# A change to a kernel

A Trainium2 kernel in raw Bass. Each change is traced through the code before it is run; then its result is given, and at the end why.

## The inputs

From the reference program:

~~~python
D_MODEL = 1024
BATCH = 1
SEQ = 256
DEPTH = 1
CHUNK = 64
LEFT_CHUNKS = 8
BAND = LEFT_CHUNKS + 1
N_HEADS = 16
HEAD_DIM = 64
D_ATTN = N_HEADS * HEAD_DIM
MAX_REL = 128
D_RNN = D_MODEL
N_RG_BLOCKS = 16
RG_BLOCK = D_RNN // N_RG_BLOCKS
CONV_W = 4
RG_C = 8.0
D_FF = ((8 * D_MODEL // 3 + 255) // 256) * 256
IN_COLS = 3 * D_ATTN + 2 * D_RNN + 2 * D_MODEL
EPS = 1e-6
NEG_INF = -1e30
DEPTH_2 = 2
N_MIXERS = 2
DN_HEADS = 8
DN_HEAD_DIM = 128
DN_DIM = DN_HEADS * DN_HEAD_DIM
DN_CONV = 4
DN_CHUNK = 64
DN_IN = 4 * DN_DIM + 2 * DN_HEADS
MB_HEADS = 8
MB_HEAD_DIM = D_MODEL // MB_HEADS
MB_DIM = MB_HEADS * MB_HEAD_DIM
MB_BLOCK = 256
MB_TOPK = 3
MB_QCHUNK = 16
D_FF_2 = 4 * D_MODEL
RMS_EPS = 1e-6
N_DN_LAYERS = (DEPTH_2 + 1) // 2
N_MB_LAYERS = DEPTH_2 // 2
_drawn_inputs = setup_inputs
def setup_inputs(seed=0):
    out = dict(first_inputs(seed))
    for name, value in second_inputs(seed + 1).items():
        if name != "x":
            out[name + "_2"] = value
    return out
def setup_inputs(seed=0):
    import zlib
    import numpy as np
    out = dict(_drawn_inputs(seed))
    spreads = {}
    factors = {'b_merge': 32.961,
     'conv_b': 2.708,
     'b_rg_r': 59.542,
     'b_rg_i': 39.567,
     'mix_norm_g_2': 2.701,
     'dn_out_norm_g_2': 5.394,
     'final_norm_g_2': 7.711,
     'mlp_norm_g_2': 8.0}
    for name, (base, spread) in spreads.items():
        noise = np.random.default_rng([zlib.crc32(name.encode()), seed]).standard_normal(out[name].shape)
        drawn = base * np.exp(spread * noise) if base else spread * noise
        out[name] = __import__('jax').numpy.asarray(drawn.astype(out[name].dtype))
    for name, factor in factors.items():
        out[name] = (out[name] * factor).astype(out[name].dtype)
    return out
~~~

## The kernel

This version passes the check below. Parts that the changes do not touch are left out, as marked.

~~~python
from contextlib import ExitStack
import concourse.bass as bass
from concourse import mybir
F32 = mybir.dt.float32
F32R = mybir.dt.float32r
ALU = mybir.AluOpType
ACT = mybir.ActivationFunctionType
AX_X = mybir.AxisListType.X
P = 128
D = 1024
TOK = 256
KB = D // P
TT = TOK // P
SLOTS = 3
CW = 2048
NCOL = CW // KB
KROWS = CW // D
FF1 = 2816
FF2 = 4096
# ... lines 20 to 26 stand in the diff
]
TOTAL = sum(n for _, n in SEGMENTS)
VECTORS = [
    ("norm_mix_g", 8), ("b_merge", 16), ("conv_w", 32), ("conv_b", 8), ("b_rg_r", 8),
    ("b_rg_i", 8), ("rg_lambda", 8), ("norm_ffn_g", 8), ("final_norm_g", 8),
# ... lines 32 to 37 left out
        self.name, self.first, self.n = name, first, n
# ... lines 39 to 44 left out
class Step:
    def __init__(self, seg, j, i):
        self.seg, self.j, self.i = seg, j, i
        self.base = seg.first + j
        self.slot = self.base % SLOTS
    def _plus(self, n, per):
        return n if self.i is None else self.i * per + n
    @property
    def rel(self):
        return self._plus(self.j, SLOTS)
    def rel_at(self, off):
        return self._plus(self.j + off, SLOTS)
    def count(self, off=0):
        return self._plus(self.base + 1 + off, SLOTS)
    def local(self, off=0, per=1):
        return self._plus((self.j + 1) * per + off, SLOTS * per)
    def uses(self, ahead=0, per=1):
        return self._plus(((self.base + ahead) // SLOTS + 1) * per, per)
def steps(eng, seg, body, head=0, tail=0):
    for j in range(head):
        body(Step(seg, j, None))
    turns = (seg.n - head - tail) // SLOTS
    at = head
    if turns >= 2:
        with eng.Fori(0, turns, 1) as i:
            for j in range(SLOTS):
                body(Step(seg, head + j, i))
        at += turns * SLOTS
    for j in range(at, seg.n):
        body(Step(seg, j, None))
class Chain:
    def __init__(self, sem):
        self.sem, self.n = sem, 0
    def __call__(self, ins):
        self.n += 1
        ins.then_inc(self.sem, 1)
        return self.n
    def wait(self, eng, n=None):
        eng.wait_ge(self.sem, self.n if n is None else n)
def build(nc, a):
    seg = plan()
    K1 = 1024
    base = -(-nc.sbuf_base // 64) * 64
    def sb(name, shape, dt, kib):
        return nc.alloc_sbuf_tensor_at(name, shape, dt, offset=base + int(kib * K1) // 32 * 32)
    RC = sb("RC", [P, 4], F32, 111.3)
# ... lines 91 to 93 left out
    Z = 111.75
# ... lines 95 to 97 left out
    H = sb("H", [P, KB, TOK], F32, 72)
    XH = sb("XH", [P, KB, TOK], F32R, 80)
    XL = sb("XL", [P, KB, TOK], F32R, 88)
# ... lines 101 to 107 stand in the diff
    TAP = sb("TAP", [P, 1, TOK], F32, 107)
    RSTD = sb("RSTD", [P, TOK], F32, 108)
    WBA = sb("WBA", [P, KB, 16], F32, 109)
    EPSC = sb("EPSC", [P, 1], F32, 109.5)
    SP8 = sb("SP8", [P, 8], F32, 109.6)
    NSP8 = sb("NSP8", [P, 8], F32, 109.7)
# ... lines 114 to 118 left out
    SMALL = sb("SMALL", [P, 6, 16], F32, 110.3)
# ... lines 120 to 122 left out
    BETA = sb("BETA", [P, 16], F32, 111)
    BEG = sb("BEG", [P, 8], F32, 111.1)
    LAST = sb("LAST", [P, 8], F32, 111.2)
# ... lines 126 to 145 stand in the diff
    HL = sb("HL", [P, 32, TOK], F32R, Z + 32)
    SG = sb("SG", [P, SLOTS, 512], F32, Z + 64)
# ... lines 148 to 175 left out
    ext_dram = nc.dram_tensor("bias_rows", [16, 384], F32, kind="Internal").ap()
    vec_at, at = {}, 0
    for name, n in VECTORS:
        vec_at[name] = at
        at += n
    def vec(name, j):
        return VEC[:, bass.ds(j + vec_at[name], 1)]
    with ExitStack() as ctx:
        PS = ctx.enter_context(nc.psum_tensor("PS", [P, 8, 512], F32))
# ... lines 185 to 188 left out
        hi_done = sem("hi_done")
        lo_done = sem("lo_done")
# ... lines 191 to 197 stand in the diff
          dve pool sg_done hp_done hh_done hl_done tap0 tap1 tap2 tap3 tapped silu_done ba_done beta_done
          ey_done g_ready gc_sum gc_done sm_ready l2sq l2sum l2sd rnc unit_rows l2done b_done b_read dt_ready
# ... lines 200 to 203 left out
        s_ = type("Sems", (), s)
        block = ctx.enter_context(nc.Block())
        def cols(w, c0, n=NCOL):
            return w.rearrange("(k p) n -> p k n", p=P)[:, :, bass.ds(c0, n)]
# ... lines 208 to 215 stand in the diff
            if name == "mv":
                return cols(a["mb_w_in"], rel * NCOL + 2048)
            if name == "mq":
                return cols(a["mb_w_in"], (rel % 2) * D + (rel // 2) * NCOL)
            if name in ("u0", "u1"):
                return cols(a["mlp_w_up"][int(name[1])], rel * NCOL)
            if name in ("w0", "w1"):
                return rows(a["mlp_w_down"][int(name[1])], rel * KROWS)
# ... lines 224 to 227 left out
        def fetch(eng, st):
            if st.i is not None or st.base >= SLOTS:
                eng.wait_ge(lo_done, st.count(-SLOTS))
            name = st.seg.name
            k = KROWS if name in ("fo", "w0", "w1") else KB
            dst = RAW[:, st.slot, :].rearrange("p (k n) -> p k n", k=k)
            eng.dma_start(dst, source(name, st.rel)).then_inc(raw_in[st.slot], 16)
# ... lines 235 to 238 left out
        def split_hi(act, st, ahead="next"):
            n = ahead_of(st) if ahead == "next" else ahead
            if n is None:
                return
            k = slot_of(st, n)
            act.wait_ge(raw_in[k], st.uses(n, 16))
            if st.i is not None or st.base + n >= SLOTS:
                act.wait_ge(mm_done, st.count(n - SLOTS))
            act.activation(WH[:, k], RAW[:, k], ACT.Copy).then_inc(hi_done, 1)
        def split_lo(dve, st, ahead="next"):
            n = ahead_of(st) if ahead == "next" else ahead
            if n is None:
                return
            k = slot_of(st, n)
            dve.wait_ge(hi_done, st.count(n))
            dve.tensor_tensor(WL[:, k], RAW[:, k], WH[:, k].bitcast(F32), ALU.subtract).then_inc(lo_done, 1)
# ... lines 255 to 261 left out
        def multiply(pe, st, xh, xl, pieces=None, tokens_out=False, between=None):
            pe.wait_ge(lo_done, st.count())
            bank_free(pe, st)
            h = WH[:, st.slot].rearrange("p (k n) -> p k n", k=KB)
            l = WL[:, st.slot].rearrange("p (k n) -> p k n", k=KB)
            for b in range(2):
                if b and between:
                    between()
                out = PS[:, st.slot, b * TOK:(b + 1) * TOK]
                part = slice(b * P, b * P + P)
                for k in range(KB):
                    if pieces is not None and b == 0 and k % 2 == 0:
                        pe.wait_ge(pieces[0], pieces[1] + k // 2 + 1)
                    if tokens_out:
                        mm = product_t(pe, out, xh[:, k, part], xl[:, k, part], h[:, k], l[:, k], k == 0, k == KB - 1)
                    else:
                        mm = product(pe, out, h[:, k, part], l[:, k, part], xh[:, k], xl[:, k], k == 0, k == KB - 1)
            mm.then_inc(mm_done, 1)
# ... lines 280 to 283 left out
        def multiply_rows(pe, st, ready):
# ... lines 285 to 288 left out
            first = st.i is None and st.j == 0
# ... lines 290 to 308 left out
        FINAL = 6
# ... lines 310 to 331 left out
        def norm_high(act, m, p, squares=squares):
            wait_h(act, m, p)
            if m != FINAL:
                for j in (2 * p, 2 * p + 1):
                    ins = act.activation(XH[:, j], H[:, j], ACT.Copy, scale=weight(m, j))
# ... lines 337 to 339 left out
        def norm_low(dve, m, p):
            dve.wait_ge(s_.xh_ready, 4 * m + p + 1)
            for j in (2 * p, 2 * p + 1):
                ins = dve.scalar_tensor_tensor(out=XL[:, j], in0=H[:, j], scalar=weight(m, j), in1=XH[:, j].bitcast(F32),
# ... lines 344 to 371 left out
        def norm_root(act, m):
            act.wait_ge(s_.sum_done, m + 1)
            if m == 2:
                act.activation(SDC[:, 0:2], PS[:, 4, 0:4].rearrange("p (c x) -> p c x", x=2)[:, :, 0], ACT.Sqrt,
                               bias=EPSC[:], scale=1.0 / D).then_inc(s_.sd_done, 1)
                act.wait_ge(s_.second_in, 1)
                act.activation(SDC[:, 2:4], SDC[:, 2:4], ACT.Sqrt, bias=EPSC[:], scale=1.0 / D).then_inc(s_.sd_done, 1)
            elif m == FINAL:
                act.activation(RH[:], PS[:, 4, 0:TOK], ACT.Sqrt, bias=EPSC[:], scale=1.0 / D).then_inc(s_.sd_done, 1)
            else:
                act.activation(SDC[:, 0:2], PS[:, 4, 0:2], ACT.Sqrt, bias=EPSC[:], scale=1.0 / D).then_inc(s_.sd_done, 1)
# ... lines 383 to 392 left out
        def norm_scale(dve, ch, m):
# ... lines 394 to 412 left out
            ch.wait(dve)
            if m in (3, 5):
                ch(dve.tensor_tensor(RSTD[:], RSTD[:], RSTD[:], ALU.mult))
                ch.wait(dve)
        def by_rows(n):
            return RSTD[:, None, :].to_broadcast([P, n, TOK])
        def scale_rows(dve, sg, m):
            for b in range(4):
                if b < 3:
                    dve.wait_ge(s_.rows_done, 3 * h4_no[sg.name] - 2 + b)
                else:
                    dve.wait_ge(mm_done, sg.first + sg.n)
# ... lines 425 to 431 left out
        def add_rows(pool, sg):
            for b in range(4):
                pool.wait_ge(s_.rows_scaled, 4 * h4_no[sg.name] - 3 + b)
                hb = H[:, 2 * b:2 * b + 2, :]
                ins = pool.tensor_tensor(hb, hb, XN[:, 2 * b:2 * b + 2, :], ALU.add)
                if b < SLOTS:
                    ins.then_inc(freed[b], sum(1 for c in range(sg.first, sg.first + sg.n) if c % SLOTS == b))
                else:
                    ins.then_inc(s_.h4, 1)
        SCALE = {False: 64.0 ** -0.5, True: 128.0 ** -0.5}
        OUTB = (7, 3, 4, 7)
        def heads(n):
            for e in range(2):
                if n < 8:
                    rows_, j = slice(64 * e, 64 * e + 64), n
                    yield 2 * n + e, QK[rows_, j], QK[rows_, 8 + j], slice((2 * n + e) * 64, (2 * n + e) * 64 + 64), PS[rows_, 7, 0:TOK]
# ... lines 448 to 453 stand in the diff
                mm = pe.matmul(PS[:, 3 + e, P:384], q[:, P:TOK], k[:, 0:TOK], start=True, stop=True)
            mm.then_inc(s_.scored, 1)
        def attn_shift(dve, ch, n):
# ... lines 457 to 468 left out
            for e in range(2):
                for t, w in ((0, P), (1, TOK)):
                    ch.wait(dve, ch.n - 3)
                    ch(dve.tensor_reduce(out=NMX[:, 2 * e + t:2 * e + t + 1], in_=PR[:, e, P * t:P * t + w],
                                         axis=AX_X, op=ALU.max))
            ch.wait(dve)
            dve.tensor_scalar(NMX[:], NMX[:], -SCALE[True] if moba else -1.0, None, ALU.mult).then_inc(s_.shifted, 1)
        def attn_exp(act, n):
            act.wait_ge(s_.shifted, n + 1)
            for e in range(2):
                for t, w in ((0, P), (1, TOK)):
                    i = 2 * e + t
                    pr = PR[:, e, P * t:P * t + w]
                    act.activation(pr, pr, ACT.Exp, bias=NMX[:, i:i + 1], scale=SCALE[True] if n >= 8 else 1.0,
                                   accum_out=SUM[:, i:i + 1]).then_inc(s_.exped, 1)
        def attn_scale(dve, ch, n):
            dve.wait_ge(s_.exped, 4 * n + 4)
            ch(dve.reciprocal(RSUM[:], SUM[:]))
            ch.wait(dve)
            for e in range(2):
                for t, w in ((0, P), (1, TOK)):
                    pr = PR[:, e, P * t:P * t + w]
                    dve.tensor_scalar(pr, pr, RSUM[:, 2 * e + t:2 * e + t + 1], None, ALU.mult).then_inc(s_.scaled, 1)
        def attn_turn(pe, n):
            pe.wait_ge(s_.scaled, 4 * n + 4)
            if n:
                pe.wait_ge(s_.pt_ready, 2 * n)
            for e in range(2):
                for b in range(3):
                    mm = pe.transpose(PS[:, 5 + e, P * b:P * b + P], PR[:, e, P * b:P * b + P], IDENT[:])
            mm.then_inc(s_.turned, 1)
        def turned_to(n):
            return PT if n < 8 else PTM[:, n - 8]
        def attn_pt(act, n):
            act.wait_ge(s_.turned, n + 1)
            for e in range(2):
                act.activation(turned_to(n)[:, e], PS[:, 5 + e, 0:384], ACT.Copy).then_inc(s_.pt_ready, 1)
        def attn_pv(pe, n):
            pe.wait_ge(s_.pt_ready, 2 * n + 2)
            if n in (9, 10):
                pe.wait_ge(s_.shifted, 12)
            elif n:
# ... lines 511 to 519 stand in the diff
                return slice(n, n + 1), PS[:, 7, 0:TOK].rearrange("p (c t) -> p c t", c=1)
            return slice(2 * (n - 8), 2 * (n - 8) + 2), PS[:, OUTB[n - 8], :].rearrange("p (c t) -> p c t", c=2)
        def attn_oh(act, n):
            act.wait_ge(s_.pv_done, n + 1)
            b, ps = out_blocks(n)
            act.activation(OH[:, b], ps, ACT.Copy).then_inc(s_.oh_done, 1)
        def attn_ol(dve, n):
            dve.wait_ge(s_.oh_done, n + 1)
            b, ps = out_blocks(n)
            dve.tensor_tensor(OL[:, b], ps, OH[:, b].bitcast(F32), ALU.subtract).then_inc(s_.ol_done, 1)
# ... lines 530 to 532 left out
        def moba_step(t):
            return Step(seg["mq"], t, None) if t < 8 else Step(seg["mv"], t - 8, None)
        def two(ap):
            return ap.rearrange("p (c t) -> p c t", c=2)
        def bank(st):
            return two(PS[:, st.slot, :])
        @block.sync
        def _(sp):
# ... lines 541 to 547 stand in the diff
            sp.wait_ge(s_.out_done, 64)
        @block.gpsimd
        def _(pool):
            pc = Chain(s_.pool)
            pc(pool.memset(ONES[:], 1.0))
            pool.memset(EPSC[:], EPS).then_inc(s_.const, 1)
# ... lines 554 to 565 stand in the diff
            pool.wait_ge(s_.row_in, 48)
            fg, g3 = vec_at["final_norm_g"], vec_at["mix_norm_g_2"]
            pc(pool.memset(W2[:, :, 0:1], 1.0))
            pc(pool.tensor_tensor(W2[:, :, 1], VEC[:, fg:fg + KB], VEC[:, fg:fg + KB], ALU.mult))
            pc(pool.tensor_tensor(G23[:], VEC[:, fg:fg + KB], VEC[:, g3:g3 + KB], ALU.mult))
            pc.wait(pool)
            pool.tensor_tensor(WBA[:], WBA[:], G23[:, :, None].to_broadcast([P, KB, 16]), ALU.mult).then_inc(s_.prep, 1)
            norm_add(pool, pc, 0)
            iot = nc.alloc_sbuf_tensor_at("IOT", [P, TOK], mybir.dt.int32, offset=base + int((Z + 89) * K1))
            pc(pool.iota(iot[:], pattern=[[1, TOK]], base=-P, channel_multiplier=-1))
            pc.wait(pool)
            pc(pool.tensor_copy(NALI[:], iot[:]))
# ... lines 578 to 589 stand in the diff
                    pc.wait(pool)
                    pc(pool.tensor_scalar(TAP[:, 0], XR[:, j, t:t + TOK], vec("conv_w", 8 * t + j), 1.0, ALU.mult, ALU.mult))
                    pc.wait(pool)
                    ins = pool.tensor_tensor(XN[:, j], XN[:, j], TAP[:, 0], ALU.add)
                    if t < 3:
                        pc(ins)
# ... lines 596 to 606 stand in the diff
            pool.wait_ge(s_.gl_done, 1)
            for p in range(4):
# ... lines 609 to 614 stand in the diff
            pc(pool.memset(LM[:], 1.0))
            pc.wait(pool)
            pc(pool.affine_select(out=TRI[:], in_=TRI[:], compare_op=ALU.is_ge, fill=0.0, base=0,
                                  pattern=[[1, P]], channel_multiplier=-1))
            pc(pool.affine_select(out=NEGL[:], in_=NEGL[:], compare_op=ALU.is_gt, fill=NEG, base=0,
                                  pattern=[[-1, P]], channel_multiplier=1))
            pc(pool.affine_select(out=NEGU[:], in_=NEGU[:], compare_op=ALU.is_ge, fill=NEG, base=0,
                                  pattern=[[1, P]], channel_multiplier=-1))
            for l in range(7):
# ... lines 624 to 626 left out
                pc.wait(pool)
                pc(pool.affine_select(out=m[:, :, 0, :], in_=m[:, :, 0, :], compare_op=ALU.is_ge, fill=0.0, base=-w,
                                      pattern=[[-2 * w, P // (2 * w)], [0, w]], channel_multiplier=1))
                pc.wait(pool)
                pc(pool.affine_select(out=m[:, :, 0, :], in_=m[:, :, 0, :], compare_op=ALU.is_ge, fill=0.0, base=2 * w - 1,
                                      pattern=[[2 * w, P // (2 * w)], [0, w]], channel_multiplier=-1))
            norm_add(pool, pc, 1)
            add_rows(pool, seg["fo"])
            pool.wait_ge(mm_done, seg["fo"].first + seg["fo"].n)
            pc.wait(pool)
            pool.memset(UQ[:, :, 0:3], 0.0).then_inc(s_.uq_zero, 1)
            def last_tap(st):
                w = VEC[:, bass.ds(st.rel_at(-1) * 2 + vec_at["dn_conv_w_2"] + 72, 2), None].to_broadcast([P, 2, TOK])
                y = QKV[:, bass.ds(st.rel_at(-1) * 2, 2), :]
                pool.wait_ge(freed[slot_of(st, -1)], st.uses(-1))
                if st.i is not None or st.j > 1:
                    pool.wait_ge(s_.tapped, st.local(-2))
                pool.tensor_tensor(TAP2[:], UQ[:, bass.ds(st.rel_at(-1) * 2, 2), 3:TOK + 3], w, ALU.mult).then_inc(s_.tap3, 1)
# ... lines 645 to 659 left out
            for l in range(7):
                for g in range(4):
# ... lines 662 to 669 left out
                    pool.tensor_tensor(CM[:, 4 * g:4 * g + 4], AM[:, 4 * g:4 * g + 4],
                                       LM[:, l, None, :].to_broadcast([P, 4, P]), ALU.mult).then_inc(s_.c_done, 1)
            pool.wait_ge(s_.zs_done, 4)
            pool.tensor_scalar(ZS[:], ZS[:], vec("dn_out_norm_g_2", 0), 1.0, ALU.mult, ALU.mult).then_inc(s_.zg_done, 1)
# ... lines 674 to 678 left out
        def hidden_hi(act, st, width):
            k = slot_of(st, -1)
            act.activation(hid(HH, st, width), HP[:, k, 0:width * TOK].rearrange("p (c t) -> p c t", c=width),
                           ACT.Copy).then_inc(s_.hh_done, 1)
# ... lines 683 to 690 left out
        def silu_ready(act, st):
            act.wait_ge(freed[slot_of(st, -1)], st.uses(-1))
# ... lines 693 to 697 left out
        def _(act):
            act.dma_start(VEC[:], a["vectors"]).then_inc(s_.vec_in, 16)
            act.dma_start(EXT[:, 127:384], a["rel_reversed"]).then_inc(s_.tab_in, 16)
            act.dma_start(AROW[:], a["dn_a_log"].partition_broadcast(P)).then_inc(s_.row_in, 16)
            act.dma_start(DTB[:], a["dn_dt_bias"].partition_broadcast(P)).then_inc(s_.row_in, 16)
            act.dma_start(WBA[:], cols(a["dn_w_in"], 4096, 16)).then_inc(s_.row_in, 16)
            act.wait_ge(s_.vec_in, 16)
            first = Step(seg["qk"], 0, None)
            for p in range(4):
                norm_high(act, 0, p, squares=False)
            split_hi(act, first, 0)
            for p in range(4):
                squares(act, 0, p)
            split_hi(act, first, 1)
            act.wait_ge(s_.wri_zero, 1)
# ... lines 713 to 715 left out
                    act.dma_start(WRI[64 * e:64 * e + 64, r, :, 64 * e:64 * e + 64],
                                  a[w].rearrange("(j e) d f -> e d j f", e=2)[e]).then_inc(s_.wri_in, 16)
# ... lines 718 to 743 stand in the diff
                act.wait_ge(s_.gates_done, 2 * j + 1)
                act.activation(RR[:, j], RR[:, j], ACT.Exp, scale=NSP8[:, j:j + 1]).then_inc(s_.ea_done, 1)
# ... lines 746 to 775 stand in the diff
            def mix_high(p):
                act.wait_ge(s_.mix_ready, p + 1)
                act.activation(OH[:, 2 * p:2 * p + 2], MIX[:, 2 * p:2 * p + 2], ACT.Copy).then_inc(s_.mh_done, 1)
            for st in (Step(seg["ro"], j, None) for j in range(4)):
                split_hi(act, st)
# ... lines 781 to 790 left out
            def gate(st):
# ... lines 792 to 799 left out
                act.activation(SG[:, st.slot, 0:TOK], SG[:, st.slot, 0:TOK], ACT.Silu).then_inc(s_.sg_done, 1)
# ... lines 801 to 814 left out
            def tap0(st):
                for b in range(2):
                    blk = st.rel_at(-1) * 2 + b
                    act.activation(QKV[:, bass.ds(blk, 1), :], UQ[:, bass.ds(blk, 1), 0:TOK], ACT.Copy,
                                   scale=vec("dn_conv_w_2", blk)).then_inc(s_.tap0, 1)
# ... lines 820 to 822 left out
            def dq(st):
# ... lines 824 to 830 left out
                if st.i is None and st.j == 1:
                    act.wait_ge(s_.ba_done, 1)
                    for c in range(TT):
                        act.activation(BETA[:, 8 * c:8 * c + 8], PS[:, 3, 256 + 16 * c:264 + 16 * c], ACT.Sigmoid,
                                       scale=RC[:, c:c + 1]).then_inc(s_.beta_done, 1)
# ... lines 836 to 929 left out
        def _(dve):
            ch = Chain(s_.dve)
            def softplus(n, ready):
                v = [SMALL[:, i, 0:n] for i in range(6)]
                ch.wait(dve)
                dve.scalar_tensor_tensor(out=v[1], in0=v[0], scalar=-1.0, in1=v[0], op0=ALU.mult, op1=ALU.max).then_inc(s_.ey_done, 1)
                dve.wait_ge(s_.sm_ready, ready)
                ch(dve.tensor_scalar(v[2], v[1], 2.0, None, ALU.add))
                ch.wait(dve)
                ch(dve.reciprocal(v[2], v[2]))
                ch.wait(dve)
                ch(dve.tensor_tensor(v[2], v[2], v[1], ALU.mult))
                ch.wait(dve)
                ch(dve.tensor_tensor(v[3], v[2], v[2], ALU.mult))
                ch.wait(dve)
                ch(dve.tensor_scalar(v[4], v[3], 1.0 / 17, None, ALU.mult))
                for k in range(7, 0, -1):
                    ch.wait(dve)
                    ch(dve.scalar_tensor_tensor(out=v[4], in0=v[4], scalar=1.0 / (2 * k + 1), in1=v[3], op0=ALU.add, op1=ALU.mult))
                ch.wait(dve)
                ch(dve.scalar_tensor_tensor(out=v[4], in0=v[4], scalar=1.0, in1=v[2], op0=ALU.add, op1=ALU.mult))
                ch(dve.tensor_scalar(v[5], v[0], 0.0, None, ALU.max))
                ch.wait(dve)
                ch(dve.scalar_tensor_tensor(out=v[5], in0=v[4], scalar=2.0, in1=v[5], op0=ALU.mult, op1=ALU.add))
                ch.wait(dve)
                return v[5]
            def read_out(st, out, by=None):
                dve.wait_ge(mm_done, st.count())
                dve.tensor_tensor(out, bank(st), by_rows(2) if by is None else by, ALU.mult).then_inc(freed[st.slot], 1)
            dve.wait_ge(s_.vec_in, 16)
            first = Step(seg["qk"], 0, None)
            for p in range(4):
# ... lines 962 to 994 stand in the diff
                dve.wait_ge(s_.th_done, 4 * h + 4)
                ch(dve.tensor_tensor(MU[:, hb], RR[:, hb], RR[:, hb], ALU.mult))
                ch.wait(dve)
                dve.scalar_tensor_tensor(out=MU[:, hb], in0=MU[:, hb], scalar=1.0, in1=TH[:, hb], op0=ALU.add,
                                         op1=ALU.mult).then_inc(s_.mu_ready, 1)
            def scan(h):
# ... lines 1001 to 1025 stand in the diff
                dve.tensor_tensor(XL[:, blk], XN[:, blk], XH[:, blk].bitcast(F32), ALU.subtract).then_inc(s_.y_done, 1)
            def mix_lo(p):
                blk = slice(2 * p, 2 * p + 2)
                dve.wait_ge(s_.mh_done, p + 1)
                dve.tensor_tensor(OL[:, blk], MIX[:, blk], OH[:, blk].bitcast(F32), ALU.subtract).then_inc(s_.ml_done, 1)
            for st in (Step(seg["ro"], j, None) for j in range(4)):
                blk = slice(2 * st.j, 2 * st.j + 2)
                split_lo(dve, st)
                if st.j:
                    mix_lo(st.j - 1)
                dve.wait_ge(mm_done, st.count())
                dve.tensor_tensor(MU[:, blk], bank(st), GAB[:, 8 + 2 * st.j:10 + 2 * st.j], ALU.mult).then_inc(freed[st.slot], 1)
                dve.wait_ge(freed[st.slot], st.base // SLOTS + 1)
                dve.tensor_tensor(MIX[:, blk], MIX[:, blk], MU[:, blk], ALU.add).then_inc(s_.mix_ready, 1)
            mix_lo(3)
            def residual(name, m):
                for st in (Step(seg[name], j, None) for j in range(4)):
# ... lines 1043 to 1046 left out
                    dve.wait_ge(mm_done, st.count())
                    dve.tensor_tensor(hb, hb, bank(st), ALU.add).then_inc(freed[st.slot], 1)
# ... lines 1049 to 1054 left out
            def up(st):
# ... lines 1056 to 1060 left out
                dve.wait_ge(mm_done, st.count())
                dve.tensor_tensor(SG[:, st.slot, 0:TOK], PS[:, st.slot, 0:TOK], RSTD[:], ALU.mult).then_inc(s_.sg_in, 1)
# ... lines 1063 to 1084 left out
            def dq(st):
# ... lines 1086 to 1088 left out
                if st.i is None and st.j == 1:
# ... lines 1090 to 1093 left out
                    sp = softplus(16, 3)
# ... lines 1095 to 1243 left out
            dve.wait_ge(s_.sd_done, FINAL + 2)
            ch(dve.reciprocal(RSTD[:], RH[:]))
            ch.wait(dve)
            for p in range(4):
                for j in (2 * p, 2 * p + 1):
                    ins = dve.scalar_tensor_tensor(out=XN[:, j], in0=H[:, j], scalar=weight(FINAL, j), in1=RSTD[:],
                                                   op0=ALU.mult, op1=ALU.mult)
                ins.then_inc(s_.xout, 1)
        @block.tensor
        def _(pe):
            def times_x(m, tokens_out=False):
                def body(st):
                    if st.i is not None:
                        return multiply(pe, st, XH, XL, None, tokens_out)
                    multiply(pe, st, XH, XL, None if st.j else (s_.xl_ready, 4 * m), tokens_out,
# ... lines 1259 to 1299 stand in the diff
            steps(pe, seg["wo"], lambda st: multiply(pe, st, OH, OL, (s_.ml_done, 0) if st.j == 0 else None))
            steps(pe, seg["fi"], times_x(1), head=2)
            banks_free(pe, seg["fo"])
            steps(pe, seg["fo"], lambda st: multiply_rows(pe, st, st.local(0, 2)), head=1, tail=1)
            def four(b):
                return PS[:, b, :].rearrange("p (n i) -> p n i", n=4)
            def rows_of(t, first, b):
# ... lines 1307 to 1538 left out
~~~

## The check

Each version is built for the chip and then run in the instruction-level simulator with its race detector on. The run must end, and the outputs must be finite and agree with the reference within bounds. A version can fail by a data race, a semaphore race, a deadlock, NaN or inf, wrong values, a read of memory that it has not written, or a refusal by the build. The simulator fills memory that was never written with NaN and refuses most reads of bytes that still belong to an earlier tile. The race detector takes semaphore waits and drains, with what follows from them, as order. Queue order serves between TensorE's matmuls and transposes, except in the row-tile case below; on another engine it does not order a compute instruction's write after an earlier compute instruction's read, whatever the distance. It also counts as data races, when nothing orders them, two engines on one PSUM bank and 32-partition quadrant, reads included; two matmuls from different row tiles of one tiling mode into one bank and quadrant; and two Pool instructions in which different Q7 cores both read or both write the same 16 partitions, the cores being counted from each operand's start partition. A wait on an engine's compute instruction covers its earlier compute instructions. Most reads of SBUF or PSUM bytes last written under another tensor's name are refused, padding included.

## Change 1, to the kernel above

~~~diff
--- before.py
+++ after.py
@@ -20,7 +20,7 @@
 NEG = -1.0e30
 EPS = 1e-6
 SEGMENTS = [
-    ("qk", 8), ("v", 4), ("xg", 8), ("gab", 8), ("ao", 4), ("ro", 4), ("wo", 4),
+    ("xr", 4), ("qk", 8), ("v", 4), ("gr", 4), ("gab", 8), ("ao", 4), ("ro", 4), ("wo", 4),
     ("fi", FF1 // P), ("fo", FF1 // P // KROWS),
     ("dq", 12), ("dz", 4), ("do", 4), ("u0", 16), ("w0", 16),
     ("mq", 8), ("mv", 4), ("mo", 4), ("u1", 16), ("w1", 16),
@@ -101,7 +101,6 @@
     XN = sb("XN", [P, KB, TOK], F32, 96)
     VEC = sb("VEC", [P, NVEC], F32, 104)
     IDENT = sb("IDENT", [P, P], F32, 105)
-    FLIP = sb("FLIP", [P, P], F32, Z + 88.25)
     ONES = sb("ONES", [P, P], F32, 105.5)
     NALI = sb("NALI", [P, TOK], F32, 106)
     RH = sb("RH", [P, TOK], F32, 107)
@@ -126,20 +125,19 @@
     QK = sb("QK", [P, 16, TOK], F32, Z + 0)
     VT = sb("VT", [P, TT, D], F32, Z + 16)
     BIAS = sb("BIAS", [P, 16, TOK], F32, Z + 24)
-    BREV = sb("BREV", [P, 16, TOK], F32, Z + 40)
-    OH = sb("OH", [P, KB, TOK], F32R, Z + 40)
-    OL = sb("OL", [P, KB, TOK], F32R, Z + 48)
+    OH = sb("OH", [P, KB, TOK], F32R, Z + 64.25)
+    OL = sb("OL", [P, KB, TOK], F32R, Z + 72.25)
     XR = sb("XR", [P, KB, TOK + 3], F32, Z + 56)
-    GR = sb("GR", [P, KB, TOK], F32, Z + 64.25)
+    GR = sb("GR", [P, KB, TOK], F32, Z + 56)
     WRI = sb("WRI", [P, 2, KB, P], F32, Z + 72.25)
-    PR = sb("PR", [P, 2, 384], F32, Z + 80.25)
+    PR = sb("PR", [P, 2, 384], F32, Z + 88.25)
     PTM = sb("PTM", [P, 4, 2, 384], F32, Z + 24)
-    PT = sb("PT", [P, 2, 384], F32, Z + 83.25)
-    EXT = sb("EXT", [16, 384], F32, Z + 86.25)
-    GAB = sb("GAB", [P, 16, TOK], F32, Z + 0)
-    RR = sb("RR", [P, KB, TOK], F32, Z + 24)
-    RI = sb("RI", [P, KB, TOK], F32, Z + 32)
-    TH = sb("TH", [P, KB, TOK], F32, Z + 56)
+    PT = sb("PT", [P, 2, 384], F32, Z + 91.25)
+    EXT = sb("EXT", [16, 384], F32, Z + 80.25)
+    GAB = sb("GAB", [P, 16, TOK], F32, Z + 40)
+    RR = sb("RR", [P, KB, TOK], F32, Z + 40)
+    RI = sb("RI", [P, KB, TOK], F32, Z + 48)
+    TH = sb("TH", [P, KB, TOK], F32, Z + 64.25)
     MIX = sb("MIX", [P, KB, TOK], F32, Z + 16)
     MU = sb("MU", [P, KB, TOK], F32, Z + 80.25)
     HH = sb("HH", [P, 32, TOK], F32R, Z + 0)
@@ -191,7 +189,7 @@
         mm_done = sem("mm_done")
         freed = [sem(f"freed{s}") for s in range(SLOTS)]
         names = """rows_scaled vec_in wri_in kq_done tr_done on2 tab_in ext_ready ext_out bias_in row_in out_done const wri_zero
-          flip_ready bias_masked bias_turned bias_ready sq_done sq_added sum_done sd_done second_in rc_ready
+          bias_masked sq_done sq_added sum_done sd_done second_in rc_ready
           rows_ready rh_ready xh_ready xl_ready rows_done h4 h2 prep gab_done sg_in zs_done xout scored
           shifted exped scaled turned pt_ready pv_done oh_done ol_done conv_done rg_done gates_done th_done
           ea_done mu_ready rt_done ri_done scanned gl_done hs_ready yh_done y_done mix_ready mh_done ml_done
@@ -208,8 +206,8 @@
         def rows(w, r0):
             return w.rearrange("(k p) n -> p k n", p=P)[:, bass.ds(r0, KROWS), :]
         def source(name, rel):
-            if name in ("qk", "v", "xg", "gab"):
-                first = {"qk": 0, "v": 2048, "xg": 3072, "gab": 5120}[name]
+            if name in ("xr", "qk", "v", "gr", "gab"):
+                first = {"xr": 3072, "qk": 0, "v": 2048, "gr": 4096, "gab": 5120}[name]
                 return cols(a["w_in"], rel * NCOL + first)
             if name == "dq" or name == "dz":
                 return cols(a["dn_w_in"], rel * NCOL + (3072 if name == "dz" else 0))
@@ -448,6 +446,8 @@
                 else:
                     h = 2 * (n - 8) + e
                     yield h, QK[:, h], QK[:, 8 + h], slice(h * P, h * P + P), PS[:, OUTB[n - 8], e * TOK:(e + 1) * TOK]
+        def queries(ap, n):
+            return ap[:, ::-1] if n < 8 else ap
         def attn_scores(pe, n):
             for e, (_, q, k, _, _) in enumerate(heads(n)):
                 pe.matmul(PS[:, 3 + e, 0:P], q[:, 0:P], k[:, 0:P], start=True, stop=True)
@@ -511,9 +511,10 @@
                 pe.wait_ge(s_.ol_done, 9 if n == 11 else n)
             for e, (_, _, _, vc, out) in enumerate(heads(n)):
                 pt = turned_to(n)
-                pe.matmul(out[:, 0:P], VT[:, 0, vc], pt[:, e, 0:P], start=True, stop=True, skip_group_check=True)
-                pe.matmul(out[:, P:TOK], VT[:, 0, vc], pt[:, e, P:TOK], start=True, stop=False, skip_group_check=True)
-                mm = pe.matmul(out[:, P:TOK], VT[:, 1, vc], pt[:, e, TOK:384], start=False, stop=True, skip_group_check=True)
+                first, past, own = (queries(pt[:, e, P * b:P * b + P], n) for b in range(3))
+                pe.matmul(out[:, 0:P], VT[:, 0, vc], first, start=True, stop=True, skip_group_check=True)
+                pe.matmul(out[:, P:TOK], VT[:, 0, vc], past, start=True, stop=False, skip_group_check=True)
+                mm = pe.matmul(out[:, P:TOK], VT[:, 1, vc], own, start=False, stop=True, skip_group_check=True)
             mm.then_inc(s_.pv_done, 1)
         def out_blocks(n):
             if n < 8:
@@ -541,7 +542,7 @@
             for p in range(4):
                 sp.dma_start(H[:, 2 * p:2 * p + 2], a["x"].rearrange("(j p) t -> p j t", p=P)[:, 2 * p:2 * p + 2]).then_inc(x_in[p], 16)
             for name, n in SEGMENTS:
-                steps(sp, seg[name], lambda st: fetch(sp, st), head=SLOTS if name == "qk" else 0)
+                steps(sp, seg[name], lambda st: fetch(sp, st), head=SLOTS if name == "xr" else 0)
             for p in range(4):
                 sp.wait_ge(s_.xout, p + 1)
                 sp.dma_start(a["out"].rearrange("(j p) t -> p j t", p=P)[:, 2 * p:2 * p + 2], XN[:, 2 * p:2 * p + 2]).then_inc(s_.out_done, 16)
@@ -554,12 +555,9 @@
             pc(pool.memset(WRI[:], 0.0))
             pool.memset(XR[:, :, 0:3], 0.0).then_inc(s_.wri_zero, 1)
             pc(pool.memset(IDENT[:], 0.0))
-            pc(pool.memset(FLIP[:], 0.0))
             pc.wait(pool)
             pool.affine_select(out=IDENT[:], in_=IDENT[:], compare_op=ALU.not_equal, fill=1.0, base=0,
                                pattern=[[-1, P]], channel_multiplier=1).then_inc(s_.const, 1)
-            pool.affine_select(out=FLIP[:], in_=FLIP[:], compare_op=ALU.not_equal, fill=1.0, base=1 - P,
-                               pattern=[[1, P]], channel_multiplier=1).then_inc(s_.flip_ready, 1)
             pool.wait_ge(s_.tab_in, 16)
             pool.tensor_copy(EXT[:, 0:127], EXT[:, 127:128].to_broadcast([16, 127])).then_inc(s_.ext_ready, 1)
             pool.wait_ge(s_.vec_in, 16)
@@ -578,12 +576,9 @@
             pc.wait(pool)
             pool.affine_select(out=NALI[:], in_=NALI[:], compare_op=ALU.is_ge, fill=NEG, base=P,
                                pattern=[[-1, TOK]], channel_multiplier=1).then_inc(s_.const, 1)
-            pool.wait_ge(s_.bias_in, 16)
-            pool.wait_ge(s_.const, 3)
-            pool.memset(BREV[64:P, :, 192:TOK], NEG).then_inc(s_.bias_masked, 1)
             for j in range(KB):
                 if j % 2 == 0:
-                    c = seg["xg"].first + j // 2
+                    c = seg["xr"].first + j // 2
                     pool.wait_ge(freed[c % SLOTS], c // SLOTS + 1)
                 pc(pool.tensor_scalar(XN[:, j], XR[:, j, 0:TOK], vec("conv_w", j), vec("conv_b", j), ALU.mult, ALU.add))
                 for t in range(1, 4):
@@ -596,11 +591,13 @@
                     else:
                         ins.then_inc(s_.conv_done, 1)
                         pool.wait_ge(s_.conv_done, j + 1)
+            pool.wait_ge(s_.bias_in, 16)
+            pool.memset(BIAS[64:P, :, 192:TOK], NEG).then_inc(s_.bias_masked, 1)
+            for j in range(KB):
+                pool.wait_ge(s_.gates_done, 2 * j + 2)
+                pc(pool.tensor_tensor(RI[:, j], RI[:, j], XN[:, j], ALU.mult))
+            pc.wait(pool)
             for h in range(2):
-                for j in range(4 * h, 4 * h + 4):
-                    pool.wait_ge(s_.gates_done, 2 * j + 2)
-                    pc(pool.tensor_tensor(RI[:, j], RI[:, j], XN[:, j], ALU.mult))
-                pc.wait(pool)
                 pool.wait_ge(s_.rt_done, h + 1)
                 hb = slice(4 * h, 4 * h + 4)
                 pool.tensor_tensor(RI[:, hb], RI[:, hb], MU[:, hb], ALU.mult).then_inc(s_.ri_done, 1)
@@ -609,6 +606,7 @@
                 pool.wait_ge(s_.scanned, 2 * p + 2)
                 blk = slice(2 * p, 2 * p + 2)
                 pool.tensor_tensor(XN[:, blk], XN[:, blk], GR[:, blk], ALU.mult).then_inc(s_.hs_ready, 1)
+            pool.wait_ge(s_.pv_done, 8)
             pc(pool.memset(TRI[:], 1.0))
             pc(pool.memset(NEGL[:], 0.0))
             pc(pool.memset(NEGU[:], 0.0))
@@ -718,26 +716,7 @@
             act.wait_ge(s_.ext_ready, 1)
             act.dma_start(ext_dram, EXT[:]).then_inc(s_.ext_out, 16)
             act.wait_ge(s_.ext_out, 16)
-            act.dma_start(BREV[:], bass.AP(tensor=ext_dram.tensor, offset=0, ap=[[1, P], [384, 16], [1, TOK]])).then_inc(s_.bias_in, 16)
-            def qk(st):
-                split_hi(act, st)
-                if st.i is None and st.j == 0:
-                    act.wait_ge(s_.const, 1)
-                    norm_root(act, 0)
-                if st.i is None and st.j == 2:
-                    act.wait_ge(s_.ey_done, 1)
-                    act.activation(SMALL[:, 1, 0:8], SMALL[:, 1, 0:8], ACT.Exp, scale=-1.0).then_inc(s_.sm_ready, 1)
-                    for n in range(8):
-                        act.wait_ge(s_.bias_turned, n + 1)
-                        act.activation(BIAS[:, 2 * n:2 * n + 2], two(PS[:, 6 + n % 2, :]), ACT.Copy).then_inc(s_.bias_ready, 1)
-            steps(act, seg["qk"], qk, head=SLOTS)
-            steps(act, seg["v"], lambda st: split_hi(act, st))
-            for st in (Step(seg["xg"], j, None) for j in range(8)):
-                split_hi(act, st)
-                attn_exp(act, st.j)
-                if st.j:
-                    attn_oh(act, st.j - 1)
-                attn_pt(act, st.j)
+            act.dma_start(BIAS[:], bass.AP(tensor=ext_dram.tensor, offset=0, ap=[[1, P], [384, 16], [1, TOK]])).then_inc(s_.bias_in, 16)
             def sigmoid(out, ps, bias):
                 return act.activation(out, ps, ACT.Sigmoid, bias=bias)
             def decay(j):
@@ -746,30 +725,53 @@
             def root(h):
                 act.wait_ge(s_.mu_ready, h + 1)
                 act.activation(MU[:, 4 * h:4 * h + 4], MU[:, 4 * h:4 * h + 4], ACT.Sqrt).then_inc(s_.rt_done, 1)
-            for st in (Step(seg["gab"], j, None) for j in range(8)):
-                j = st.j
-                split_hi(act, st)
-                if j == 0:
-                    attn_oh(act, 7)
-                    act.activation(GR[:], GR[:], ACT.Gelu_apprx_tanh).then_inc(s_.gl_done, 1)
-                if j == 5:
-                    for b in range(4):
-                        decay(b)
+            def gate_pair(j):
                 act.wait_ge(s_.rg_done, j + 1)
                 sigmoid(RR[:, j], PS[:, 3 + j % 2, 0:TOK], vec("b_rg_r", j)).then_inc(s_.gates_done, 1)
                 sigmoid(RI[:, j], PS[:, 3 + j % 2, TOK:512], vec("b_rg_i", j)).then_inc(s_.gates_done, 1)
-                act.wait_ge(freed[st.slot], st.uses())
-                sigmoid(GAB[:, 2 * j], GAB[:, 2 * j], vec("b_merge", 2 * j))
-                sigmoid(GAB[:, 2 * j + 1], GAB[:, 2 * j + 1], vec("b_merge", 2 * j + 1)).then_inc(s_.gab_done, 1)
                 act.wait_ge(s_.gates_done, 2 * j + 1)
                 act.activation(TH[:, j], RR[:, j], ACT.Tanh, scale=SP8[:, j:j + 1]).then_inc(s_.th_done, 1)
+            def merge_gate(c):
+                st = Step(seg["gab"], c, None)
+                act.wait_ge(freed[st.slot], st.uses())
+                for j in (2 * c, 2 * c + 1):
+                    ins = sigmoid(GAB[:, j], GAB[:, j], vec("b_merge", j))
+                ins.then_inc(s_.gab_done, 1)
+            for st in (Step(seg["xr"], j, None) for j in range(4)):
+                split_hi(act, st)
+                if st.j == 0:
+                    act.wait_ge(s_.const, 1)
+                    norm_root(act, 0)
+                if st.j == 2:
+                    act.wait_ge(s_.ey_done, 1)
+                    act.activation(SMALL[:, 1, 0:8], SMALL[:, 1, 0:8], ACT.Exp, scale=-1.0).then_inc(s_.sm_ready, 1)
+            for st in (Step(seg["qk"], j, None) for j in range(8)):
+                split_hi(act, st)
+                gate_pair(st.j)
+            for st in (Step(seg["v"], j, None) for j in range(4)):
+                split_hi(act, st)
+                if st.j == 0:
+                    for b in range(8):
+                        decay(b)
+                if st.j == 1:
+                    root(0)
+                    root(1)
+            for st in (Step(seg["gr"] if j < 4 else seg["gab"], j % 4, None) for j in range(8)):
+                n = st.j if st.seg is seg["gr"] else st.j + 4
+                split_hi(act, st)
+                attn_exp(act, n)
+                if n:
+                    attn_oh(act, n - 1)
+                attn_pt(act, n)
+            for st in (Step(seg["gab"], j, None) for j in range(4, 8)):
+                split_hi(act, st)
+                if st.j == 4:
+                    attn_oh(act, 7)
+                    act.activation(GR[:], GR[:], ACT.Gelu_apprx_tanh).then_inc(s_.gl_done, 1)
+                merge_gate(2 * st.j - 8)
+                merge_gate(2 * st.j - 7)
             for st in (Step(seg["ao"], j, None) for j in range(4)):
                 split_hi(act, st)
-                if st.j == 0:
-                    for b in range(4, 8):
-                        decay(b)
-                    root(0)
-                    root(1)
             for p in range(4):
                 act.wait_ge(s_.hs_ready, p + 1)
                 act.activation(XH[:, 2 * p:2 * p + 2], XN[:, 2 * p:2 * p + 2], ACT.Copy).then_inc(s_.yh_done, 1)
@@ -962,33 +964,6 @@
                 norm_low(dve, 0, p)
             split_lo(dve, first, 0)
             split_lo(dve, first, 1)
-            def qk(st):
-                split_lo(dve, st)
-                if st.i is None and st.j == 0:
-                    norm_scale(dve, ch, 0)
-                read_out(st, QK[:, bass.ds(st.rel * 2, 2), :])
-                if st.i is None and st.j == 1:
-                    lam = vec_at["rg_lambda"]
-                    ch(dve.tensor_scalar(SMALL[:, 0, 0:8], VEC[:, lam:lam + 8], -1.0, None, ALU.mult))
-                    sp = softplus(8, 1)
-                    ch(dve.tensor_scalar(SP8[:], sp, 8.0, None, ALU.mult))
-                    ch(dve.tensor_scalar(NSP8[:], sp, -8.0, None, ALU.mult))
-            steps(dve, seg["qk"], qk, head=SLOTS)
-            def read_v(st):
-                read_out(st, VT[:, :, bass.ds(st.rel * NCOL, NCOL)], RC[:, 0:2, None].to_broadcast([P, TT, NCOL]))
-            def v(st):
-                split_lo(dve, st)
-                read_v(st)
-            steps(dve, seg["v"], v)
-            dve.wait_ge(s_.bias_ready, 8)
-            for st in (Step(seg["xg"], j, None) for j in range(8)):
-                j = st.j
-                attn_shift(dve, ch, j)
-                split_lo(dve, st)
-                attn_scale(dve, ch, j)
-                read_out(st, XR[:, 2 * j:2 * j + 2, 3:TOK + 3] if j < 4 else GR[:, 2 * j - 8:2 * j - 6])
-                if j:
-                    attn_ol(dve, j - 1)
             def one_less_square(h):
                 hb = slice(4 * h, 4 * h + 4)
                 dve.wait_ge(s_.ea_done, 4 * h + 4)
@@ -1001,25 +976,60 @@
                 dve.wait_ge(s_.ri_done, h + 1)
                 for b in range(4 * h, 4 * h + 4):
                     dve.tensor_tensor_scan(XN[:, b], RR[:, b], RI[:, b], 0.0, ALU.mult, ALU.add).then_inc(s_.scanned, 1)
-            for st in (Step(seg["gab"], j, None) for j in range(8)):
+            def tiles(ap):
+                return ap.rearrange("p c (b t) -> p c b t", b=TT)
+            def read_v(st):
+                read_out(st, VT[:, :, bass.ds(st.rel * NCOL, NCOL)], RC[:, 0:2, None].to_broadcast([P, TT, NCOL]))
+            for st in (Step(seg["xr"], j, None) for j in range(4)):
                 split_lo(dve, st)
                 if st.j == 0:
+                    norm_scale(dve, ch, 0)
+                    dve.wait_ge(s_.wri_zero, 1)
+                read_out(st, XR[:, 2 * st.j:2 * st.j + 2, 3:TOK + 3])
+                if st.j == 1:
+                    lam = vec_at["rg_lambda"]
+                    ch(dve.tensor_scalar(SMALL[:, 0, 0:8], VEC[:, lam:lam + 8], -1.0, None, ALU.mult))
+                    sp = softplus(8, 1)
+                    ch(dve.tensor_scalar(SP8[:], sp, 8.0, None, ALU.mult))
+                    ch(dve.tensor_scalar(NSP8[:], sp, -8.0, None, ALU.mult))
+            for st in (Step(seg["qk"], j, None) for j in range(8)):
+                split_lo(dve, st)
+                dve.wait_ge(mm_done, st.count())
+                out = tiles(QK[:, 2 * st.j:2 * st.j + 2])
+                if st.j < 4:
+                    out = out[:, :, :, ::-1]
+                rows_ = tiles(by_rows(2))
+                dve.tensor_tensor(out, tiles(bank(st)), rows_, ALU.mult).then_inc(freed[st.slot], 1)
+            for st in (Step(seg["v"], j, None) for j in range(4)):
+                split_lo(dve, st)
+                if st.j == 1:
+                    one_less_square(0)
+                    one_less_square(1)
+                read_v(st)
+                if st.j == 3:
+                    scan(0)
+            dve.wait_ge(s_.bias_masked, 1)
+            for st in (Step(seg["gr"] if j < 4 else seg["gab"], j % 4, None) for j in range(8)):
+                n = st.j if st.seg is seg["gr"] else st.j + 4
+                attn_shift(dve, ch, n)
+                split_lo(dve, st)
+                attn_scale(dve, ch, n)
+                read_out(st, GR[:, 2 * n:2 * n + 2] if n < 4 else GAB[:, 2 * n - 8:2 * n - 6])
+                if n:
+                    attn_ol(dve, n - 1)
+                if n == 1:
+                    scan(1)
+            for st in (Step(seg["gab"], j, None) for j in range(4, 8)):
+                split_lo(dve, st)
+                if st.j == 4:
                     attn_ol(dve, 7)
-                dve.wait_ge(mm_done, st.count())
-                dve.tensor_tensor(GAB[:, 2 * st.j:2 * st.j + 2], bank(st), by_rows(2), ALU.mult).then_inc(freed[st.slot], 1)
-                if st.j == 5:
-                    one_less_square(0)
+                read_out(st, GAB[:, 2 * st.j:2 * st.j + 2])
             for st in (Step(seg["ao"], j, None) for j in range(4)):
                 j = st.j
                 split_lo(dve, st)
                 dve.wait_ge(mm_done, st.count())
                 dve.wait_ge(s_.gab_done, 8)
                 dve.tensor_tensor(MIX[:, 2 * j:2 * j + 2], bank(st), GAB[:, 2 * j:2 * j + 2], ALU.mult).then_inc(freed[st.slot], 1)
-                if j == 0:
-                    one_less_square(1)
-                if j == 1:
-                    scan(0)
-                    scan(1)
             for p in range(4):
                 blk = slice(2 * p, 2 * p + 2)
                 dve.wait_ge(s_.yh_done, p + 1)
@@ -1259,41 +1269,37 @@
                              between=lambda: norm_point(pe, m, 2 * st.j))
                     norm_point(pe, m, 2 * st.j + 1)
                 return body
-            def qk(st):
-                if st.i is None and st.j == 1:
+            for st in (Step(seg["xr"], j, None) for j in range(4)):
+                if st.j == 1:
                     pe.wait_ge(s_.const, 2)
                 times_x(0)(st)
-                if st.i is None and st.j == 2:
-                    pe.wait_ge(s_.bias_masked, 1)
-                    pe.wait_ge(s_.flip_ready, 1)
-                    for n in range(8):
-                        if n >= 2:
-                            pe.wait_ge(s_.bias_ready, n - 1)
-                        pe.matmul(two(PS[:, 6 + n % 2, :]), FLIP[:], BREV[:, 2 * n:2 * n + 2], start=True, stop=True).then_inc(s_.bias_turned, 1)
-            steps(pe, seg["qk"], qk, head=SLOTS)
-            steps(pe, seg["v"], lambda st: multiply(pe, st, XH, XL, tokens_out=True))
-            c = seg["xg"].first - 1
-            pe.wait_ge(freed[c % SLOTS], c // SLOTS + 1)
-            attn_scores(pe, 0)
-            for st in (Step(seg["xg"], j, None) for j in range(8)):
-                multiply(pe, st, XH, XL)
-                if st.j:
-                    attn_pv(pe, st.j - 1)
-                attn_turn(pe, st.j)
-                if st.j < 7:
-                    attn_scores(pe, st.j + 1)
             pe.wait_ge(s_.wri_in, 64)
-            for st in (Step(seg["gab"], j, None) for j in range(8)):
+            for st in (Step(seg["qk"], j, None) for j in range(8)):
                 j = st.j
                 multiply(pe, st, XH, XL)
-                if j == 0:
-                    attn_pv(pe, 7)
                 pe.wait_ge(s_.conv_done, j + 1)
                 if j >= 2:
                     pe.wait_ge(s_.gates_done, 2 * j - 2)
                 for r in range(2):
                     mm = pe.matmul(PS[:, 3 + j % 2, r * TOK:(r + 1) * TOK], WRI[:, r, j], XN[:, j], start=True, stop=True)
                 mm.then_inc(s_.rg_done, 1)
+            steps(pe, seg["v"], lambda st: multiply(pe, st, XH, XL, tokens_out=True))
+            c = seg["gr"].first - 1
+            pe.wait_ge(freed[c % SLOTS], c // SLOTS + 1)
+            pe.wait_ge(s_.gates_done, 16)
+            attn_scores(pe, 0)
+            for st in (Step(seg["gr"] if j < 4 else seg["gab"], j % 4, None) for j in range(8)):
+                n = st.j if st.seg is seg["gr"] else st.j + 4
+                multiply(pe, st, XH, XL)
+                if n:
+                    attn_pv(pe, n - 1)
+                attn_turn(pe, n)
+                if n < 7:
+                    attn_scores(pe, n + 1)
+            for st in (Step(seg["gab"], j, None) for j in range(4, 8)):
+                multiply(pe, st, XH, XL)
+                if st.j == 4:
+                    attn_pv(pe, 7)
             pe.wait_ge(s_.ol_done, 8)
             steps(pe, seg["ao"], lambda st: multiply(pe, st, OH, OL))
             steps(pe, seg["ro"], lambda st: multiply(pe, st, XH, XL, (s_.y_done, 0) if st.j == 0 else None))
~~~

### Trace

1. Inventory, in diff order.
- SEGMENTS: `("xr", 4)` goes first, and `xg` becomes `xr` plus `gr`. Index bases move.
- SBUF: FLIP and BREV go. OH, OL, GR, PR, PT, EXT, GAB, RR, RI and TH move.
- Semaphores: flip_ready, bias_turned, bias_ready go.
- `source`: column starts 3072 and 4096 for xr and gr.
- `queries`: reversed view of PT in `attn_pv` for n < 8.
- SP: three peeled fetches move from qk to xr.
- Pool: FLIP goes. The NEG mask goes onto BIAS after the convolution. The RI products precede both halves. A `pv_done` wait precedes TRI.
- ACT, DVE, PE: xr, qk with gates, v, then gr plus half of gab with attention, then the rest of gab.

2. Segment bases. Running sums give xr 0 to 3, qk 4 to 11, v 12 to 15, gr 16 to 19, gab 20 to 27, ao at 28. The old order was qk 0, v 8, xg 12, gab 20, ao 28. Both prefixes total 28, so slots from ao onward are unchanged. The body of `plan()` is left out. The sums follow from SEGMENTS order, which SP also uses for fetching, and `first` is the base of a segment.

3. SP fetch, first trips. `steps(sp, seg[name], ..., head=SLOTS if name == "xr" else 0)` peels j = 0, 1, 2 of xr. Their bases are 0, 1, 2, so `st.base >= SLOTS` is false and they go at once. raw_in[0], raw_in[1], raw_in[2] each reach 16. With n = 4, turns is (4 - 3) // 3 = 0, and j = 3 is emitted plainly: base 3, `count(-SLOTS)` = 3 + 1 - 3 = 1, so SP waits for lo_done >= 1. The next fetch, qk j = 0, base 4, slot 1, has i = 0 in its loop and waits for lo_done >= 4 + 1 - 3 = 2. SP is in order, so base 4 lies behind both waits.

4. Who supplies the first lo_done? The ACT prologue is printed and no hunk touches it: `first = Step(seg["qk"], 0, None)`, then `split_hi(act, first, 0)` and `split_hi(act, first, 1)`. The DVE prologue holds the same line, followed by `split_lo(dve, first, 0)` and `split_lo(dve, first, 1)`. Could a hunk have rewritten `first` out of sight? The ACT line lies between the hunks at old 609 and 718, and the DVE line between those at 746 and 962. Hunk offsets are -2 entering 718 and +2 entering 962, matching the offsets that the preceding hunks leave. The line is unchanged in both places.

5. Values in `split_hi(act, first, 0)`. Previously seg["qk"].first was 0: slot 0, raw_in[0] >= 16, no mm_done wait. Now base = 4. The slot is 4 % 3 = 1, and `st.uses(n, 16)` = (4 // 3 + 1) * 16 = 32. ACT therefore waits for raw_in[1] >= 32. The body of `slot_of` is left out, but any slot would need a second fill: each raw_in stands at 16 until SP passes lo_done >= 1. The following guard, `st.base + n >= SLOTS`, is now true and asks mm_done >= `count(-3)` = 2 as well.

6. The cycle.
- ACT waits for raw_in[1] = 32, which needs the base-4 fetch.
- SP cannot issue base 3, let alone base 4, until lo_done >= 1.
- lo_done is incremented in `split_lo` on DVE. Its first call executes `dve.wait_ge(hi_done, st.count(n))` with count(0) = 4 + 1 = 5.
- hi_done is incremented in `split_hi` on ACT, which is blocked before its first one, so it stays 0.
- PE begins xr base 0 with `pe.wait_ge(lo_done, st.count())`, that is lo_done >= 1, so mm_done stays 0 too.

Could another path raise these counts? The printed increments of hi_done and lo_done are only those in the two split functions. The xr loops on ACT and DVE, which call `split_hi(act, st)` and `split_lo(dve, st)`, stand after the prologue on the same queues and are never reached. Nothing here depends on timing. Even with raw data present, ACT would still need two finished products whose weights nobody has split: bases 0 and 1 have no printed splitter, if the default look-ahead is two.

7. Does something fail before the stall? ACT first runs `norm_high(act, 0, p, squares=False)` on x and DVE waits vec_in, both untouched. Pool runs memsets, IDENT and, once ACT's table load lands, the EXT fill under `pool.wait_ge(s_.tab_in, 16)`. EXT now spans Z + 80.25 to 81.75 KiB; no printed early writer shares it. MU starts at the same offset but is written much later. Pool's `norm_add(pool, pc, 0)` needs squares, which ACT issues only after the blocked call, so Pool stops there at the latest.

8. Space. The highest new printed tensor is PT: Z + 91.25 + 3 = Z + 94.25 KiB, that is 206 KiB or 210,944 bytes above base. The Trainium skill's SBUF page gives about 208 KiB usable, 212,992 bytes, leaving 2,048 for base. `nc.sbuf_base` is not printed, and the left-out tensors may reach as high. No refusal can be derived.

9. Remaining overlays.
- IOT occupies Z + 89 to 90 inside PR's Z + 88.25 to 91.25. DVE reaches attention only past `dve.wait_ge(s_.bias_masked, 1)`, incremented by Pool after its NALI copy: covered.
- GR lies on XR. The same wait follows Pool's `conv_done` waits, so the taps have been read.
- GAB lies on RR and RI. `scan(1)` comes at n = 1 and the first GAB write at n = 4. In between DVE waits for `exped`, which ACT raises only after a later DVE `shifted`, and that covers the scan's reads.
- MU on EXT: ACT passes `act.wait_ge(s_.ext_out, 16)` before raising the `ea_done` that MU's writer awaits.

10. Reversal. DVE writes queries with `out[:, :, :, ::-1]` per 128-token tile for st.j < 4. PT columns come out reversed and `queries` reads them back with `ap[:, ::-1]`, restoring order for n < 8. BIAS takes the unflipped table, consistent with a reversed query row. This is arithmetic that the run never reaches.

11. Weighing. The certain fault is the stale `first = Step(seg["qk"], 0, None)`: its base went from 0 to 4 when xr took the front, and it closes a cycle among ACT, SP and DVE (with PE idle behind it) on every schedule, before any product. The space margin is only a possibility and the overlays close. The forecast is a deadlock at the first weight split.

Verdict before the run: it deadlocks (chance of passing: 3 in 100).

### Result

The version deadlocked.

~~~text
DeadlockException: Deadlock detected!
simulate(): machine quiescent with 16 timeline(s) still parked — deadlock:
  core 0 I-1213: parked on SemWait { wait: SyncWait { sync_type: semaphore, id: 101, ant_name: Some("raw_in1"), wait_mode: sem_ge_imm, wait_value: Some(32), wait_reg: None }, receive_overhead_ns: 4 }
  core 0 I-143: parked on SemWait { wait: SyncWait { sync_type: semaphore, id: 108, ant_name: Some("lo_done"), wait_mode: sem_ge_imm, wait_value: Some(1), wait_reg: None }, receive_overhead_ns: 0 }
  core 0 I-2575: parked on SemWait { wait: SyncWait { sync_type: semaphore, id: 107, ant_name: Some("hi_done"), wait_mode: sem_ge_imm, wait_value: Some(5), wait_reg: None }, receive_overhead_ns: 7 }
  core 0 I-4366: parked on SemWait { wait: SyncWait { sync_type: semaphore, id: 108, ant_name: Some("lo_done"), wait_mode: sem_ge_imm, wait_value: Some(1), wait_reg: None }, receive_overhead_ns: 12 }
  core 0 I-700: parked on SemWait { wait: SyncWait { sync_type: semaphore, id: 128, ant_name: Some("sq_done"), wait_mode: sem_ge_imm, wait_value: Some(2), wait_reg: None }, receive_overhead_ns: 35 }
[cut]
~~~

## Trying a fix

Steps 4 to 6 found it: ACT is parked on raw_in1 at 32, DVE on hi_done at 5, and both lo_done waits stand at 1. The prologues of ACT and DVE must both take their first step from xr, base 0. The message is cut.

~~~diff
--- before.py
+++ after.py
@@ -701,5 +701,5 @@
             act.dma_start(WBA[:], cols(a["dn_w_in"], 4096, 16)).then_inc(s_.row_in, 16)
             act.wait_ge(s_.vec_in, 16)
-            first = Step(seg["qk"], 0, None)
+            first = Step(seg["xr"], 0, None)
             for p in range(4):
                 norm_high(act, 0, p, squares=False)
@@ -960,5 +960,5 @@
                 dve.tensor_tensor(out, bank(st), by_rows(2) if by is None else by, ALU.mult).then_inc(freed[st.slot], 1)
             dve.wait_ge(s_.vec_in, 16)
-            first = Step(seg["qk"], 0, None)
+            first = Step(seg["xr"], 0, None)
             for p in range(4):
                 norm_low(dve, 0, p)
~~~

With base 0, ACT waits for 16 on the first two raw_in semaphores and DVE for hi_done 1 and 2, all reachable; lo_done then frees PE and SP. The patch adds no wait and no space. What remains is whatever the early stall hid: the moved overlays, the reversed views and the gates now in PSUM banks 3 and 4. The printed waits appear to cover them, though the left-out body of attn_shift could still disagree with reversed queries. Chance of passing: 73 in 100.

The patched version failed with a data race.

~~~text
RaceCondition: Serialization hazard (Pool instruction with Q7 core 0 writing SBUF partitions 64-79 then Pool instruction with Q7 core 4 writing SBUF partitions 64-79): the earlier instruction is Pool instruction #80 and engine Pool is only synchronized with Pool instructions through #79 when the current instruction issues; two Q7 cores both reading, or both writing, the same 16 SBUF partitions at the same time can corrupt data and hang the Pool engine (seen on trn2 hardware). Make the Pool engine wait for the earlier instruction's completion before it issues the current one.
Earlier instruction:
I-832 :  PL Memset wait:S[bias_in]>=16 out=[dt.float32@BIAS_85_set+262336:[[4096, 64], [256, 16], [1, 64]]] mode=Const constant=4048155338  update:S[bias_masked]++1
Current instruction:
[cut]
~~~

### A second try, on top of the first

The first try closed the deadlock; that fault hid another, and the message is now a serialization hazard on Pool. Its earlier instruction, #80, is the BIAS memset that waits on bias_in and increments bias_masked. It starts at partition 64, so core 0 serves partitions 64-79. The current instruction is cut; the next Pool write in the code is the RI product over all partitions from 0, where core 4 serves 64-79. Only gates_done, raised by ACT, stands between them, and Pool is synchronized through #79 only. Change 1 set this off by placing the memset directly before the products. Pool has to wait for bias_masked itself, straight after the memset, so that every later Pool instruction is covered. No other printed Pool write starts off partition 0.

~~~diff
--- before.py
+++ after.py
@@ -594,4 +594,5 @@
             pool.wait_ge(s_.bias_in, 16)
             pool.memset(BIAS[64:P, :, 192:TOK], NEG).then_inc(s_.bias_masked, 1)
+            pool.wait_ge(s_.bias_masked, 1)
             for j in range(KB):
                 pool.wait_ge(s_.gates_done, 2 * j + 2)
~~~

The memset raises bias_masked to 1 on completion, with nothing later in its way, so the wait cannot close a cycle; DVE waits for the same value and is undisturbed. Core 0 has then finished partitions 64-79 before core 4 writes them. The remaining risk lies in stages not yet reached: the decays, the scans, attention over the moved PR and PT, and the reversed views, whose values no run has compared yet. Chance of passing: 73 in 100.

The patched version passed the check.

The run confirms both repairs together; no run tested the wait alone, and the patched version was not run on a chip. It cures both faults and keeps the whole change. It gives up only the overlap of the BIAS memset with the first RI product. "the gates now in PSUM banks 3 and 4" is false as a novelty: `PS[:, 3 + j % 2, ...]` held them before the change too. The printed code shows no other place to mend.

## Why change 1 failed

The rule for the first fault is semaphore arithmetic in the code: a wait whose count depends on work behind that same wait is never met. Before the change the `first` lines were right because `qk` had base 0. A chip would hang too: the Trainium skill's page on debugging hangs names unsatisfiable semaphore waits as a usual cause (not run).

The second rule counts Q7 cores from each operand's start partition, and queue order on Pool does not hold the cores together. The Trainium skill's GPSIMD page says that a core starts its share of the next instruction while others may still be writing.

Before the change, Pool's next write waited for `freed` of `xg`. DVE raised that only past `dve.wait_ge(s_.bias_ready, 8)`, which needed PE products issued behind `pe.wait_ge(s_.bias_masked, 1)`. The change removed this chain, and `gates_done` does not depend on `bias_masked`.

The trace in hindsight. The forecast was right, with the true cause of the first stop. Steps 4 to 6 decided it, and they hold.

Step 7's Pool stop rested on the left-out body of `norm_add`; the sq_done park agrees with it, though the message does not name the engine. Step 6's look-ahead of two and step 8's `nc.sbuf_base` rested on unseen lines; a program was built, so space did not stop it. The overlays of step 9 and the reversal of step 10 were not reached in the first run; the patched version, which keeps them, passed. Step 11's "the overlays close" says more than step 9 tested: `OH` on `TH` and `OL` on `WRI` are new overlays that no step examines.

No step tests the `BIAS[64:P, :, 192:TOK]` memset against the Pool multiply that follows it. That was the second fault, hidden by the deadlock and shown once the first try had removed it.

To carry over. When a segment is put in front of a streamed sequence, check every prologue that names the former first segment: recompute its slot, fill count and semaphore thresholds from the new base on each engine. When a Pool instruction is added or moved, or a wait between two of them goes, compare the start partitions of their operands. Where different cores would both read or both write the same 16 partitions, check which wait now separates the two instructions.
